# Transformer layer with retention, MoBA attention and top-4 mixture of experts

A Trainium2 kernel in raw Bass, and a series of changes to it. Each change is traced through the code, then its result is given.

The kernel runs one layer over 256 tokens: RMS norm, twelve input projection chunks, retention and MoBA heads, an output projection, then a router with 32 experts taken in rounds of 64 slots and a final norm. The sync block streams weights into `ring`, a buffer of 24 slots of 1 MiB that is refilled in pairs. The tensor block issues all matmuls and transposes into the eight banks of `PS`, while the scalar and vector blocks move results out and compute activations, softmax and norms. Each block is its own instruction stream, and explicit semaphores order them: loads add 16 to a semaphore, compute instructions add 1. `chunk_used` counts the weight chunks that the tensor block has consumed, and the sync block waits on it before it overwrites a slot that held a chunk.

## The inputs

The reference program's inputs, by name, type and shape:

~~~text
x: float32 [1, 256, 1024]
norm1_w: float32 [1, 1024]
w_in: float32 [1, 1024, 3072]
ret_norm_w: float32 [1, 512]
w_out: float32 [1, 1024, 1024]
norm2_w: float32 [1, 1024]
w_router: float32 [1, 1024, 32]
b_router: float32 [1, 32]
w1: float32 [1, 32, 1024, 2048]
b1: float32 [1, 32, 2048]
w2: float32 [1, 32, 1024, 1024]
b2: float32 [1, 32, 1024]
final_norm_w: float32 [1024]
~~~

## The kernel

This version passes the check below. Parts that the changes do not touch are left out, as marked.

~~~python
import concourse.bass as bass
from concourse import mybir
from contextlib import ExitStack
F32 = mybir.dt.float32
BF16 = mybir.dt.bfloat16
I32 = mybir.dt.int32
ALU = mybir.AluOpType
ACT = mybir.ActivationFunctionType
AX = mybir.AxisListType
P = 128
SEQ = 256
T = SEQ // P
D = 1024
C = D // P
RET_HEADS, RET_DK, RET_DV = 4, 64, 128
MOBA_HEADS, MOBA_DH, MOBA_ROPE = 8, 64, 16
D_IN = 3072
E = 32
TOPK = 4
F = 1024
SLOTS = 64
ROUNDS = SEQ // SLOTS
BANK = 512
LIMIT, ALPHA = 7.0, 1.702
RMS_EPS, GN_EPS = 1e-5, 1e-6
SLOTS_1M = 24
SLOT_COLS = 2048
PAIRS = SLOTS_1M // 2
WIN_COLS = SLOT_COLS // C
WIN_CHUNKS = D_IN // WIN_COLS
WOUT_CHUNKS = C // 2
HEAD_CHUNKS = WIN_CHUNKS + WOUT_CHUNKS
W1_CHUNKS = C // 2
W2_CHUNKS = C // 4
STEP_CHUNKS = W1_CHUNKS + W2_CHUNKS
ROUND_CHUNKS = E * STEP_CHUNKS
PEEL = 7
UNROLL = 12
ITERS = (E - PEEL - 1) // UNROLL
TURNS = UNROLL * STEP_CHUNKS // PAIRS
LAST = E - 1
BIAS_STEP = 3
assert PEEL + ITERS * UNROLL + 1 == E and TURNS * PAIRS == UNROLL * STEP_CHUNKS
SENTINEL = 3.0e38
LT_BANK, LOGIT_BANK = (3, 0), (1, 4)
WARM_TOPK, WARM_PLACE = 24, 16
WARM_X, WARM_WIN = 26, 12
DGE_SCRATCH = 1024
RQ, RK, RV, RG, MQ, MK, MV = 0, 256, 512, 1024, 1536, 2048, 2560
CHUNK_COL = [MQ, MK, MQ + 256, MK + 256, MV, MV + 256, RQ, RK, RV, RV + 256, RG, RG + 256]
FIRST_ORDER = [0, 1, 2, 3, 4, 5, 10, 11, 6, 8, 7, 9]
WOUT_ORDER = [2, 3, 0, 1]
KEPT_PARTS = [("ident", P), ("slot", 2 * SLOTS), ("row", E)]
HEAD_PARTS = [("before", P), ("causal", P), ("decay", RET_HEADS * SEQ), ("ret_cos", T * RET_DK), ("ret_sin", T * RET_DK),
              ("moba_cos", T * MOBA_ROPE), ("moba_sin", T * MOBA_ROPE)]
KEPT_COLS = sum(n for _, n in KEPT_PARTS)
HEAD_COLS = sum(n for _, n in HEAD_PARTS)
LATE_PARTS = [("wr", C * E), ("logits", T * (E + TOPK)), ("marked", T * (E + TOPK)), ("expl", T * E), ("brb", E)]
def col(e):
    return slice(e, e + 1) if isinstance(e, int) else bass.ds(e, 1)
def half_cols(half):
    return slice(half * BANK, (half + 1) * BANK)
def local_expert(i, j):
    return i * UNROLL + j
def step_chunks(j):
    return W1_CHUNKS if j == 0 else W2_CHUNKS if j == E else STEP_CHUNKS
def down_chunk(j, k):
    return k if j == E else k - W1_CHUNKS
def place_in_stream(j, k):
    return k if j == 0 else j * STEP_CHUNKS - W2_CHUNKS + k
def pair_of(j, k):
    return place_in_stream(j, k) % PAIRS
def pair_count(r, i, j, k):
    g = place_in_stream(j, k)
    per_round = len(range(g % PAIRS, ROUND_CHUNKS, PAIRS))
    return 16 * (r * per_round + i * TURNS + (g // PAIRS + 1))
def layer_kernel(nc, x, norm1_w, w_in, ret_norm_w, w_out, norm2_w, w_router, b_router,
                 w1, b1, w2, b2, final_norm_w, consts, out):
    x_v = x.rearrange("b (t p) d -> p (b t) d", p=P)
    out_v = out.rearrange("b (t p) d -> p (b t) d", p=P)
    win_v = w_in.rearrange("l (c p) n -> p (l c) n", p=P)
# ... lines 82 to 85 left out
    with ctx:
        def sb(name, shape, dt=F32):
            return ctx.enter_context(nc.sbuf_tensor(name, shape, dt))
        def sem(name):
            return ctx.enter_context(nc.semaphore(name))
        ctx.enter_context(nc.allow_non_contiguous_dma(reason="norm weights, one element per partition and tile"))
        PS = ctx.enter_context(nc.psum_tensor("PS", [P, 8 * BANK], F32))
        def bank(b, n=1):
            return PS[:, b * BANK:(b + n) * BANK]
        ring = sb("ring", [P, SLOTS_1M, SLOT_COLS])
        cst = sb("cst", [P, KEPT_COLS])
        resid = sb("resid", [P, T, D])
        work = sb("work", [P, 12 * SEQ + 5 * SEQ])
        nat_flat = ring[:, HEAD_CHUNKS:HEAD_CHUNKS + 3, :].rearrange("p s n -> p (s n)")
        nat = nat_flat.rearrange("p (t n) -> p t n", t=T)
        mixT = ring[:, HEAD_CHUNKS + 3, :].rearrange("p (c n) -> p c n", c=C)
        hT = ring[:, HEAD_CHUNKS + 4, :].rearrange("p (t c n) -> p t c n", t=T, c=C)
        head_cst = ring[:, HEAD_CHUNKS + 5, 0:HEAD_COLS]
        late = sb("late", [P, BANK])
        n1w = sb("n1w", [P, C])
        n2w = sb("n2w", [P, C])
        stat = sb("stat", [P, 64])
        gn_rstd = sb("gn_rstd", [P, T * RET_HEADS])
# ... lines 109 to 117 left out
        for name, n in KEPT_PARTS:
            c_at[name] = cst[:, at:at + n]
            at += n
        at = 0
        for name, n in HEAD_PARTS:
            c_at[name] = head_cst[:, at:at + n]
            at += n
        at = 0
# ... lines 126 to 128 left out
        ident, before, causal = (c_at[n] for n in ("ident", "before", "causal"))
        wr = c_at["wr"].rearrange("p (c e) -> p c e", c=C)
        logits = c_at["logits"].rearrange("p (t e) -> p t e", t=T)
        marked = c_at["marked"].rearrange("p (t e) -> p t e", t=T)
        expl = c_at["expl"].rearrange("p (t e) -> p t e", t=T)
        brb = c_at["brb"]
        bn = c_at["expl"][:, 0:T * RET_HEADS * 6].rearrange("p (g s) -> p g s", s=6)
        gn = c_at["expl"][:, T * RET_HEADS * 6:T * RET_HEADS * 8].rearrange("p (g s) -> p g s", s=2)
        resid_v = resid[:, :, :].rearrange("p t (q i s) -> p t q s i", q=C // 2, s=2)
        def x_cols(t, c):
            return resid_v[:, t, c // 2, c % 2, :]
        decay = c_at["decay"].rearrange("p (h n) -> p h n", h=RET_HEADS)
        slot_id = c_at["slot"]
        row_id = c_at["row"]
        ret_cos = c_at["ret_cos"].rearrange("p (t d) -> p t d", t=T)
        ret_sin = c_at["ret_sin"].rearrange("p (t d) -> p t d", t=T)
        moba_cos = c_at["moba_cos"].rearrange("p (t d) -> p t d", t=T)
        moba_sin = c_at["moba_sin"].rearrange("p (t d) -> p t d", t=T)
        qkT = work[:, 0:12 * SEQ].rearrange("p (i n) -> p i n", n=SEQ)
        prob = work[:, 3072:3840].rearrange("p (s n) -> p s n", s=2)
        n1_rows = work[0:C, 3072:3200]
        probT = ring[:, HEAD_CHUNKS + 6, 0:768].rearrange("p (s n) -> p s n", s=2)
        decayed = prob
        retw = ring[:, HEAD_CHUNKS + 6, 768:1280]
        ret = nat[:, :, RQ:RQ + 512]
        h2T = work[:, 0:2048].rearrange("p (t c n) -> p t c n", t=T, c=C)
        lT = work[:, 3072:3328].rearrange("p (t n) -> p t n", t=T)
        b1_sb = work[0:2 * E, 3328:4352]
        b2_sb = work[2 * E:3 * E, 3328:4352]
        dump = work[:, 2048:2048 + D]
        dump_end = work[:, 1280:1280 + D]
        fnw = ring[:, 2 * (ROUND_CHUNKS % PAIRS), 0:D]
        gh = work[:, 0:512].rearrange("p (c s) -> p c s", c=C)
        pick = work[:, 512:640].rearrange("p (t s) -> p t s", t=T)
        pickg = work[:, 640:896].rearrange("p (t s) -> p t s", t=T)
        putb = work[:, 896:1152]
        bsel = work[0:2 * E, 1152:1216]
        g_sb = work[:, 1280:1792]
        a_sb = work[:, 1792:2304]
        s_sb = work[:, 2304:2816]
        aT = work[:, 2816:3328].rearrange("p (c n) -> p c n", c=4)
        gx = g_sb
        y_sb = late[:, :]
        scr = sb("scr", [P, 256])
        gsig = nat[:, :, MK:MK + 512]
        gatesT = scr[2 * E:3 * E, 0:SEQ]
        head_full = [sem(f"head_full{s}") for s in range(HEAD_CHUNKS)]
        pair_full = [sem(f"pair_full{d}") for d in range(PAIRS)]
        chunk_used = sem("chunk_used")
        x_in = [sem(f"x_in{k}") for k in range(T + 1)]
        cst_in = sem("cst_in")
        ident_in = sem("ident_in")
        n1w_in = sem("n1w_in")
        n1wT_done = sem("n1wT_done")
        win0_in = sem("win0_in")
        small_in = sem("small_in")
        fnw_in = sem("fnw_in")
        warm_w_ready = sem("warm_w_ready")
        warm = sem("warm")
        retw_in = sem("retw_in")
        gated = sem("gated")
        late_in = sem("late_in")
        out_done = sem("out_done")
# ... lines 192 to 195 left out
        xT_done = sem("xT_done")
        hT_ready = sem("hT_ready")
        nat_ready = sem("nat_ready")
        roped = sem("roped")
# ... lines 200 to 259 left out
        out_ready = sem("out_ready")
        def run_experts(eng, step, r):
            for j in range(PEEL):
                step(r, 0, j)
            with eng.Fori(0, ITERS) as i:
                for j in range(PEEL, PEEL + UNROLL):
                    step(r, i, j)
            step(r, 0, LAST)
            step(r, 0, E)
        def up_done(j, n):
            return n * STEP_CHUNKS + (HEAD_CHUNKS + (W1_CHUNKS if j == 0 else W1_CHUNKS - W2_CHUNKS))
        def down_done(j, n):
            return n * STEP_CHUNKS + (HEAD_CHUNKS + (0 if j == E else W1_CHUNKS))
        block = ctx.enter_context(nc.Block())
        @block.sync
        def _(sp):
            def load_win(j, c0, c1, done):
                dst = ring[:, j, :].rearrange("p (c n) -> p c n", c=C)
                cols = slice(CHUNK_COL[j], CHUNK_COL[j] + WIN_COLS)
                sp.dma_start(dst[:, c0:c1, :], win_v[:, c0:c1, cols]).then_inc(done, 16)
            for half in range(2):
                sp.dma_start(resid[:, 0, half_cols(half)], x_v[:, 0, half_cols(half)]).then_inc(x_in[half], 16)
            load_win(0, 0, C // 2, win0_in)
            sp.dma_start(resid[:, 1, :], x_v[:, 1, :]).then_inc(x_in[2], 16)
            load_win(0, C // 2, C, head_full[0])
            load_win(1, 0, C, head_full[1])
            sp.dma_start(head_cst, consts[:, KEPT_COLS:]).then_inc(cst_in, 16)
            for j in range(2, WIN_CHUNKS):
                load_win(j, 0, C, head_full[j])
            for j, pair in enumerate(WOUT_ORDER):
                s = WIN_CHUNKS + j
                dst = ring[:, s, :].rearrange("p (c n) -> p c n", c=2)
                sp.dma_start(dst, wout_v[:, 2 * pair:2 * pair + 2, :]).then_inc(head_full[s], 16)
            sp.dma_start(cst[:, P:], consts[:, P:KEPT_COLS]).then_inc(small_in, 16)
            for q in range(C // 2):
                sp.dma_start(n2w[:, 2 * q:2 * q + 2], norm2_w[0, 2 * q * P:2 * (q + 1) * P]
                             .rearrange("(p s) -> p s", s=2)).then_inc(small_in, 16)
            sp.dma_start(retw, ret_norm_w.broadcast_to([P, 512])).then_inc(retw_in, 16)
            sp.dma_start(brb, b_router.broadcast_to([P, E])).then_inc(small_in, 16)
            sp.dma_start(wr.rearrange("p (q s) n -> p q (s n)", s=2),
                         w_router.rearrange("l (q p s) n -> p (l q) (s n)", p=P, s=2)).then_inc(small_in, 16)
            def load(r, i, j, k):
                e, d = local_expert(i, j), pair_of(j, k)
                dst = ring[:, 2 * d:2 * d + 2, :].rearrange("p a n -> p (a n)")
                if j < E and k < W1_CHUNKS:
                    sp.dma_start(dst, w1_v[e, k, :, :]).then_inc(pair_full[d], 16)
                else:
                    sp.dma_start(dst, w2_v[e - 1, down_chunk(j, k), :, :]).then_inc(pair_full[d], 16)
            for g in FIRST_ORDER:
                if g == 10:
                    sp.wait_ge(decayed_ready, RET_HEADS)
                    sp.wait_ge(chunk_used, WIN_CHUNKS)
                elif g == 11:
                    sp.wait_ge(probT_ready, MOBA_HEADS)
# ... lines 314 to 321 left out
                else:
                    sp.wait_ge(chunk_used, min(2 * g + 2, HEAD_CHUNKS))
                if g < W1_CHUNKS:
                    load(0, 0, 0, g)
                else:
                    load(0, 0, 1 + (g - W1_CHUNKS) // STEP_CHUNKS, (g - W1_CHUNKS) % STEP_CHUNKS)
            def step_loads(r, i, j):
                for k in range(step_chunks(j)):
                    g = place_in_stream(j, k)
                    if g < PAIRS:
                        if isinstance(r, int):
                            continue
                        sp.wait_ge(chunk_used, r * ROUND_CHUNKS + HEAD_CHUNKS)
                    else:
                        sp.wait_ge(chunk_used, r * ROUND_CHUNKS + i * (UNROLL * STEP_CHUNKS)
                                   + (HEAD_CHUNKS + g - PAIRS + 1))
                    load(r, i, j, k)
            run_experts(sp, step_loads, 0)
            sp.wait_ge(most_ready, 1)
            most_v = sp.value_load(most_i[0:1, 0:1], min_val=0, max_val=SEQ)
            with sp.If(most_v > SLOTS):
                with sp.Fori(1, ROUNDS) as r:
                    run_experts(sp, step_loads, r)
                sp.wait_ge(chunk_used, ROUNDS * ROUND_CHUNKS + HEAD_CHUNKS)
            sp.wait_ge(chunk_used, ROUND_CHUNKS + HEAD_CHUNKS - PAIRS + 1)
            sp.dma_start(fnw, final_norm_w.rearrange("(a n) -> a n", a=1).broadcast_to([P, D])).then_inc(fnw_in, 16)
            for k in range(2 * T):
                t, cols = k // 2, half_cols(k % 2)
                sp.wait_ge(out_ready, k + 1)
                sp.dma_start(out_v[:, t, cols], resid[:, t, cols]).then_inc(out_done, 16)
            sp.wait_ge(out_done, 16 * 2 * T)
        @block.scalar
        def _(act):
            act.dma_start(ident, consts[:, 0:P]).then_inc(ident_in, 16)
            act.dma_start(n1_rows, norm1_w.rearrange("l (c p) -> (l c) p", p=P)).then_inc(n1w_in, 16)
            act.wait_ge(warm, 1)
            nc.scalar.activation(stat[:, 63:64], stat[:, 62:63], ACT.Sqrt)
            for t in range(T):
                if t == 0:
                    act.wait_ge(x_in[0], 16)
                act.wait_ge(x_in[t + 1], 16)
                if t:
                    act.wait_ge(sumsq_ready, t)
                nc.scalar.activation(work[:, 0:D], resid[:, t, :], ACT.Square, scale=1.0 / 32.0,
                                     accum_out=stat[:, t:t + 1]).then_inc(sumsq_ready, 1)
            act.wait_ge(var_ready, 1)
            nc.scalar.activation(stat[:, 4:6], stat[:, 2:4], ACT.Sqrt).then_inc(std_ready, 1)
            def take_proj(j):
                act.wait_ge(chunk_used, j + 1)
                c0 = CHUNK_COL[j]
                for t in range(T):
                    ins = nc.scalar.activation(nat[:, t, c0:c0 + WIN_COLS],
                                               bank(4 + j % 2)[:, t * WIN_COLS:(t + 1) * WIN_COLS], ACT.Copy,
                                               scale=stat[:, 6 + t:7 + t])
                ins.then_inc(nat_ready, 1)
            def exps(g):
                for h in (2 * g, 2 * g + 1):
                    act.wait_ge(negmax_ready, h + 1)
                    for t, (a, b) in enumerate(((0, P), (P, 3 * P))):
                        nc.scalar.activation(prob[:, h % 2, a:b], prob[:, h % 2, a:b], ACT.Exp,
                                             bias=stat[:, 8 + 2 * (h % 2) + t:9 + 2 * (h % 2) + t],
                                             scale=MOBA_DH ** -0.5,
                                             accum_out=stat[:, 12 + 2 * (h % 2) + t:13 + 2 * (h % 2) + t]
                                             ).then_inc(exp_ready, 1)
# ... lines 386 to 403 left out
            for t in range(T):
# ... lines 405 to 410 left out
                act.wait_ge(sumsq_ready, T + t)
                nc.scalar.activation(dump, resid[:, t, :], ACT.Square, scale=1.0 / 32.0,
                                     accum_out=stat[:, t:t + 1]).then_inc(sumsq_ready, 1)
                act.wait_ge(var_ready, 2 + t)
# ... lines 415 to 419 left out
            def take_rows(n):
                act.wait_ge(sig_ready, n)
                act.wait_ge(glin_ready, n)
                act.wait_ge(rows_done, n)
                nc.scalar.activation(gx, bank(4), ACT.Copy).then_inc(rows_ready, 1)
            def expert_act(r, i, j):
                n = r * E + local_expert(i, j)
                if j < E:
                    act.wait_ge(gate_ready, n + 1)
                    nc.scalar.activation(s_sb, g_sb, ACT.Sigmoid, scale=ALPHA).then_inc(sig_ready, 1)
                if j < LAST:
                    take_rows(n + 1)
                if j > 0:
                    act.wait_ge(chunk_used, down_done(j, n))
                    nc.scalar.activation(y_sb, bank(5), ACT.Copy).then_inc(y_ready, 1)
                if j < E:
# ... lines 436 to 446 left out
            def final_std(t):
                act.wait_ge(var_ready, 4 + t)
                nc.scalar.activation(stat[:, 4 + t:5 + t], stat[:, 2 + t:3 + t], ACT.Sqrt).then_inc(std_ready, 1)
# ... lines 450 to 457 left out
        def _(dve):
            steps = [0]
            def link(ins):
                steps[0] += 1
                ins.then_inc(dve_step, 1)
                dve.wait_ge(dve_step, steps[0])
# ... lines 464 to 466 left out
            def w_cols(w, c0):
                return w[:, c0:c0 + 4].unsqueeze(2).broadcast_to([P, 4, P])
            dve.wait_ge(n1wT_done, 1)
            link(nc.vector.tensor_copy(n1w[:, :], bank(6)[:, 0:C]))
            for b in range(4):
                t, c0 = b // 2, 4 * (b % 2)
                dve.wait_ge(xT_done, b + 1)
                nc.vector.tensor_tensor(hT[:, t, c0:c0 + 4, :], bank(b).rearrange("p (c n) -> p c n", c=4),
                                        w_cols(n1w, c0), ALU.mult).then_inc(hT_ready, 1)
            dve.wait_ge(sumsq_ready, T)
            nc.vector.tensor_scalar(stat[:, 2:4], stat[:, 0:2], RMS_EPS, None, ALU.add).then_inc(var_ready, 1)
            dve.wait_ge(std_ready, 1)
            nc.vector.reciprocal(stat[:, 6:8], stat[:, 4:6]).then_inc(rstd_ready, 1)
            dve.wait_ge(cst_in, 16)
            nc.vector.tensor_copy(before_w[:, :], before)
            rotations = [0]
# ... lines 483 to 494 left out
                    def table(tab, a, b):
                        return tab[:, t, a:b].unsqueeze(1).broadcast_to([P, heads, b - a])
# ... lines 497 to 504 left out
            def take_qkT(i, tile):
                dve.wait_ge(qkT_done, i + 1)
                nc.vector.tensor_copy(qkT[:, tile:tile + 2, :],
                                      bank(6).rearrange("p (i n) -> p i n", i=2)).then_inc(qkT_ready, 1)
# ... lines 509 to 524 left out
            def normalise(g):
                for h in (2 * g, 2 * g + 1):
                    dve.wait_ge(exp_ready, 2 * h + 2)
                    if h >= 2:
                        dve.wait_ge(prob_ready, h - 1)
                    r = stat[:, 28 + 2 * (h % 2):30 + 2 * (h % 2)]
                    link(nc.vector.reciprocal(r, stat[:, 12 + 2 * (h % 2):14 + 2 * (h % 2)]))
                    nc.vector.tensor_scalar(prob[:, h % 2, 0:P], prob[:, h % 2, 0:P], r[:, 0:1], None, ALU.mult)
                    nc.vector.tensor_scalar(prob[:, h % 2, P:3 * P], prob[:, h % 2, P:3 * P], r[:, 1:2], None,
                                            ALU.mult).then_inc(prob_ready, 1)
            def take_probT(g):
                for h in (2 * g, 2 * g + 1):
                    dve.wait_ge(probT_done, h + 1)
                    nc.vector.tensor_copy(probT[:, h % 2, :], bank(2 if h % 2 == 0 else 7)[:, 0:3 * P]
                                          ).then_inc(probT_ready, 1)
            def take_pv(g):
                dve.wait_ge(pv_done, g + 1)
                nc.vector.tensor_copy(mixT[:, 4 + g, :], bank(3)[:, 0:SEQ]).then_inc(pv_taken, 1)
# ... lines 543 to 570 left out
            for h in range(RET_HEADS):
# ... lines 572 to 576 left out
                nc.vector.tensor_tensor(decayed[:, h % 2, SEQ:SEQ + P], s[:, SEQ:SEQ + P], decay[:, h, 0:P],
                                        ALU.mult).then_inc(decayed_ready, 1)
            dve.wait_ge(retw_in, 16)
            dve.wait_ge(nat_ready, WIN_CHUNKS)
            dve.wait_ge(siglu_ready, T)
# ... lines 582 to 607 left out
            for i in range(2):
                dve.wait_ge(retT_done, i + 1)
                nc.vector.tensor_copy(mixT[:, 2 * i:2 * i + 2, :],
                                      bank(4 + i).rearrange("p (i n) -> p i n", i=2)).then_inc(retT_ready, 1)
            dve.wait_ge(small_in, 16 * (C // 2 + 3))
            nc.vector.tensor_tensor(wr, wr, n2w[:, :].unsqueeze(2).broadcast_to([P, C, E]),
                                    ALU.mult).then_inc(wr_ready, 1)
            def rms_var(t):
                dve.wait_ge(sumsq_ready, T + t + 1)
                nc.vector.tensor_scalar(stat[:, 2 + t:3 + t], stat[:, t:t + 1], RMS_EPS, None,
                                        ALU.add).then_inc(var_ready, 1)
            def rms_reciprocal(t):
                dve.wait_ge(std_ready, 2 + t)
                return nc.vector.reciprocal(stat[:, 6 + t:7 + t], stat[:, 4 + t:5 + t])
            def take_lT(t):
                dve.wait_ge(lT_done, t + 1)
                nc.vector.tensor_copy(lT[:, t, :], bank(LT_BANK[t])[:, 0:P]).then_inc(lT_ready, 1)
            dve.wait_ge(wout_done, 1)
            nc.vector.tensor_tensor(resid[:, 0, :], resid[:, 0, :], bank(2, 2), ALU.add).then_inc(x2_ready, 1)
            rms_var(0)
            rms_reciprocal(0)
            dve.wait_ge(chunk_used, HEAD_CHUNKS)
            nc.vector.tensor_tensor(resid[:, 1, :], resid[:, 1, :], bank(6, 2), ALU.add).then_inc(x2_ready, 1)
            for b in range(2):
                dve.wait_ge(h2T_done, b + 3)
# ... lines 633 to 659 left out
            def make_pick(e):
                for t in range(T):
                    ins = nc.vector.tensor_scalar(pick[:, t, :], slot_id[:, 0:SLOTS], place[:, t, col(e)],
                                                  stat[:, 6 + t:7 + t], ALU.is_equal, ALU.mult)
                ins.then_inc(pick_ready, 1)
            def make_pickg(e):
                for t in range(T):
                    ins = nc.vector.tensor_scalar(pickg[:, t, :], slot_id, place[:, t, col(e)], gates[:, t, col(e)],
                                                  ALU.is_equal, ALU.mult)
                ins.then_inc(pickg_ready, 1)
            def make_bsel(e):
                nc.vector.tensor_copy(bsel, row_id[0:2 * E, col(e)].broadcast_to([2 * E, SLOTS])
                                      ).then_inc(bsel_ready, 1)
            def take_gather(n):
                dve.wait_ge(gather_done, n)
                nc.vector.tensor_tensor(gh.rearrange("p (h c) s -> p h c s", h=2),
                                        bank(4).rearrange("p (c h s) -> p h c s", c=4, h=2),
                                        n2w[:, :].rearrange("p (h c) -> p h c", h=2).unsqueeze(3)
                                        .broadcast_to([P, 2, 4, SLOTS]), ALU.mult).then_inc(gh_ready, 1)
            def take_put(n):
                dve.wait_ge(put_done, n)
                nc.vector.tensor_copy(putb, bank(4)[:, 0:SEQ]).then_inc(put_ready, 1)
            def expert_dve(r, i, j):
# ... lines 683 to 687 left out
                if j < LAST:
# ... lines 689 to 692 left out
                    make_pick(e + 1)
                dve.wait_ge(chunk_used, up_done(j, n))
                nc.vector.tensor_scalar(g_sb, bank(0), LIMIT, None, ALU.min).then_inc(gate_ready, 1)
                nc.vector.tensor_scalar(a_sb, bank(1), LIMIT, -LIMIT, ALU.min, ALU.max).then_inc(lin_ready, 1)
                dve.wait_ge(gate_ready, n + 1)
                dve.wait_ge(lin_ready, n + 1)
                nc.vector.scalar_tensor_tensor(a_sb, a_sb, 1.0, g_sb, ALU.add, ALU.mult).then_inc(glin_ready, 1)
                dve.wait_ge(glin_ready, n + 1)
                dve.wait_ge(sig_ready, n + 1)
                nc.vector.tensor_tensor(a_sb, a_sb, s_sb, ALU.mult).then_inc(act_ready, 1)
                if j < LAST:
                    take_gather(n + 1)
                take_put(n + 1)
            def softmax(t):
                dve.wait_ge(topexp_ready, t + 1)
                link(nc.vector.scalar_tensor_tensor(gates[:, t, 0:E], marked[:, t, 0:E], SENTINEL, expl[:, t, :],
                                                    ALU.is_equal, ALU.mult))
                link(nc.vector.reduce_sum(stat[:, 24 + t:25 + t], gates[:, t, 0:E], AX.X))
                link(nc.vector.reciprocal(stat[:, 26 + t:27 + t], stat[:, 24 + t:25 + t]))
                link(nc.vector.tensor_scalar(gates[:, t, 0:E], gates[:, t, 0:E], stat[:, 26 + t:27 + t], None, ALU.mult))
            def take_gather0(half):
                dve.wait_ge(gather0_done, half + 1)
                return nc.vector.tensor_tensor(gh[:, 4 * half:4 * half + 4, :],
                                               bank(4 + half)[:, 0:4 * SLOTS].rearrange("p (c s) -> p c s", c=4),
                                               n2w[:, 4 * half:4 * half + 4].unsqueeze(2).broadcast_to([P, 4, SLOTS]),
                                               ALU.mult)
# ... lines 719 to 743 left out
            def final_var(t):
                dve.wait_ge(sumsq_ready, 2 * T + 2 * t + 2)
                nc.vector.tensor_scalar(stat[:, 2 + t:3 + t], stat[:, 32 + 2 * t:33 + 2 * t], RMS_EPS,
                                        stat[:, 33 + 2 * t:34 + 2 * t], ALU.add, ALU.add).then_inc(var_ready, 1)
            def final_reciprocal(t):
                dve.wait_ge(std_ready, 4 + t)
                link(nc.vector.reciprocal(stat[:, 6 + t:7 + t], stat[:, 4 + t:5 + t]))
            def final_norm(t, half):
                cols = half_cols(half)
                nc.vector.scalar_tensor_tensor(resid[:, t, cols], resid[:, t, cols], stat[:, 6 + t:7 + t],
                                               fnw[:, cols], ALU.mult, ALU.mult).then_inc(out_ready, 1)
            dve.wait_ge(pick_ready, E)
            for k in range(2 * T):
                t, half = k // 2, k % 2
                dve.wait_ge(combined, 4 * E - 3 + k)
                nc.vector.tensor_tensor(resid[:, t, half_cols(half)], resid[:, t, half_cols(half)],
                                        bank(2 + 4 * t + half), ALU.add).then_inc(final_ready, 1)
                if k == 2:
# ... lines 762 to 771 left out
        def _(pe):
            mm = nc.tensor.matmul
            def keep_warm(times):
                for _ in range(times):
                    mm(bank(5)[:, 0:P], ones_w[:, :], ones_w[:, :], start=True, stop=True)
            pe.wait_ge(warm_w_ready, 1)
            keep_warm(WARM_X)
            pe.wait_ge(ident_in, 16)
            def transpose_x(t, half):
                pe.wait_ge(x_in[half if t == 0 else 2], 16)
                for c in range(4):
                    cols = slice((4 * half + c) * P, (4 * half + c + 1) * P)
                    last = nc.tensor.transpose(bank(2 * t + half)[:, c * P:(c + 1) * P], resid[:, t, cols], ident)
                last.then_inc(xT_done, 1)
            transpose_x(0, 0)
            pe.wait_ge(n1w_in, 16)
            nc.tensor.transpose(bank(6)[:, 0:C], n1_rows, ident[0:C, 0:C]).then_inc(n1wT_done, 1)
            transpose_x(0, 1)
            keep_warm(WARM_WIN)
            def project_part(j, t, c0, c1):
                w = ring[:, j, :].rearrange("p (c n) -> p c n", c=C)
                for c in range(c0, c1):
                    last = mm(bank(4 + j % 2)[:, t * WIN_COLS:(t + 1) * WIN_COLS], hT[:, t, c, :], w[:, c, :],
                              start=(c == 0), stop=(c == C - 1))
                return last
            def project(j):
                pe.wait_ge(head_full[j], 16)
                if j >= 2:
                    pe.wait_ge(nat_ready, j - 1)
                for t in range(T):
                    last = project_part(j, t, 0, C)
                last.then_inc(chunk_used, 1)
            def project_first():
                pe.wait_ge(win0_in, 16)
                pe.wait_ge(hT_ready, 1)
                project_part(0, 0, 0, C // 2)
                for half in range(2):
                    transpose_x(1, half)
                pe.wait_ge(head_full[0], 16)
                pe.wait_ge(hT_ready, 2)
                project_part(0, 0, C // 2, C)
                pe.wait_ge(hT_ready, 4)
                project_part(0, 1, 0, C).then_inc(chunk_used, 1)
            def transpose_qk(i, j, nr):
                pe.wait_ge(roped, nr)
                if i:
                    pe.wait_ge(qkT_ready, i)
                for a in range(2):
                    for t in range(T):
                        last = nc.tensor.transpose(bank(6)[:, a * SEQ + t * P:a * SEQ + (t + 1) * P],
                                                   nat[:, t, CHUNK_COL[j] + a * P:CHUNK_COL[j] + (a + 1) * P], ident)
                last.then_inc(qkT_done, 1)
            def scores(g):
                pair = (2 * g, 2 * g + 1)
                rows = [slice(0, 64), slice(64, 128)]
                if g:
                    pe.wait_ge(masked, 2 * g)
                for h in pair:
                    q, k = qkT[rows[h % 2], 4 + h // 2, :], qkT[rows[h % 2], 8 + h // 2, :]
                    mm(bank(h % 2)[:, 0:P], q[:, 0:P], k[:, 0:P], start=True, stop=True)
                for h in pair:
                    q, k = qkT[rows[h % 2], 4 + h // 2, :], qkT[rows[h % 2], 8 + h // 2, :]
                    mm(bank(h % 2)[:, P:3 * P], q[:, P:SEQ], k, start=True, stop=True).then_inc(score_done, 1)
            def transpose_prob(g):
                for h in (2 * g, 2 * g + 1):
                    pe.wait_ge(prob_ready, h + 1)
                    for b in range(3):
                        last = nc.tensor.transpose(bank(2 if h % 2 == 0 else 7)[:, b * P:(b + 1) * P],
                                                   prob[:, h % 2, b * P:(b + 1) * P], ident)
                    last.then_inc(probT_done, 1)
            def prob_v(g):
# ... lines 843 to 846 left out
                for a, b, key, block, first, end in ((0, P, 0, 0, True, True), (P, SEQ, 0, 1, True, False),
                                                     (P, SEQ, 1, 2, False, True)):
                    for h in (2 * g, 2 * g + 1):
                        v = nat[:, key, MV + h * MOBA_DH:MV + (h + 1) * MOBA_DH]
                        last = mm(bank(3)[64 * (h % 2):64 * (h % 2) + 64, a:b], v,
                                  probT[:, h % 2, block * P:(block + 1) * P], start=first, stop=end)
                last.then_inc(pv_done, 1)
            def ret_scores(g):
                if g:
                    pe.wait_ge(decayed_ready, 2 * g)
                for h in (2 * g, 2 * g + 1):
                    r = slice(64 * (h % 2), 64 * (h % 2) + 64)
                    mm(bank(6 + h % 2)[:, 0:SEQ], qkT[r, 2 + h // 2, 0:P], qkT[r, h // 2, :], start=True, stop=True)
                for h in (2 * g, 2 * g + 1):
                    r = slice(64 * (h % 2), 64 * (h % 2) + 64)
                    mm(bank(6 + h % 2)[:, SEQ:SEQ + P], qkT[r, 2 + h // 2, P:SEQ], qkT[r, h // 2, P:SEQ],
                       start=True, stop=True).then_inc(rscore_done, 1)
            def ret_v(h):
                pe.wait_ge(decayed_ready, h + 1)
                cols = slice(h * RET_DV, (h + 1) * RET_DV)
                v = nat[:, :, RV + h * RET_DV:RV + (h + 1) * RET_DV]
                mm(bank(0)[:, cols], decayed[:, h % 2, 0:P], v[:, 0, :], start=True, stop=True)
                mm(bank(1)[:, cols], decayed[:, h % 2, P:2 * P], v[:, 0, :], start=True, stop=False)
                mm(bank(1)[:, cols], decayed[:, h % 2, 2 * P:3 * P], v[:, 1, :], start=False,
                   stop=True).then_inc(ret_done, 1)
            project_first()
            project(1)
            transpose_qk(0, 0, 1)
            project(2)
            transpose_qk(1, 1, 2)
            project(3)
            transpose_qk(2, 2, 3)
            project(4)
            transpose_qk(3, 3, 4)
            project(5)
            pe.wait_ge(qkT_ready, 4)
            scores(0)
            project(6)
            transpose_prob(0)
            scores(1)
            project(7)
            transpose_qk(4, 6, 5)
            prob_v(0)
            transpose_prob(1)
            scores(2)
            project(8)
            transpose_qk(5, 7, 6)
            prob_v(1)
            transpose_prob(2)
            scores(3)
            project(9)
            prob_v(2)
            transpose_prob(3)
            project(10)
            prob_v(3)
            pe.wait_ge(qkT_ready, 6)
            pe.wait_ge(probT_ready, MOBA_HEADS)
            ret_scores(0)
            project(11)
            pe.wait_ge(masked, MOBA_HEADS)
            ret_v(0)
            ret_v(1)
            ret_scores(1)
            def wout(s, c, t):
                w = ring[:, WIN_CHUNKS + s, :].rearrange("p (c n) -> p c n", c=2)
                for j in range(2):
                    last = mm(bank(2 + 4 * t + j), mixT[:, c, t * P:(t + 1) * P], w[:, c % 2, j * BANK:(j + 1) * BANK],
                              start=(c == 4), stop=(c == 3))
                return last
# ... lines 916 to 926 left out
            for s, pair in enumerate(WOUT_ORDER[0:2]):
                pe.wait_ge(head_full[WIN_CHUNKS + s], 16)
                for c in (2 * pair, 2 * pair + 1):
                    for t in range(T):
# ... lines 931 to 933 left out
                        if s == 0 and c % 2 == 0 and t == 0:
                            ret_v(2)
                            ret_v(3)
                last.then_inc(chunk_used, 1)
            pe.wait_ge(retT_ready, 2)
            for s in (2, 3):
                pe.wait_ge(head_full[WIN_CHUNKS + s], 16)
            for t in range(T):
                for s in (2, 3):
                    for c in (2 * WOUT_ORDER[s], 2 * WOUT_ORDER[s] + 1):
                        last = wout(s, c, t)
                    if t == T - 1:
                        last.then_inc(chunk_used, 1)
                if t == 0:
                    last.then_inc(wout_done, 1)
# ... lines 949 to 963 left out
            for t in range(T):
                pe.wait_ge(lT_ready, t + 1)
                mm(bank(LOGIT_BANK[t])[:, 0:E], lT[:, t, :], row_id, start=True, stop=True).then_inc(logits_done, 1)
            keep_warm(WARM_TOPK)
            pe.wait_ge(member_ready, 1)
# ... lines 969 to 971 left out
            mm(bank(2)[:, 2 * E:3 * E], ones_w[:, :], member[:, 0, :], start=True, stop=False)
            mm(bank(2)[:, 2 * E:3 * E], ones_w[:, :], member[:, 1, :], start=False, stop=True).then_inc(prefix_done, 1)
            keep_warm(WARM_PLACE)
            def put_transposes(n):
                pe.wait_ge(pickg_ready, n)
                for t in range(T):
                    last = nc.tensor.transpose(bank(4)[:, t * P:(t + 1) * P], pickg[:, t, :], ident)
                last.then_inc(put_done, 1)
            def gather_tile(out, c):
                for t in range(T):
                    last = mm(out, x_cols(t, c), pick[:, t, :], start=(t == 0), stop=(t == T - 1))
                return last
            def gather_rows(n):
                pe.wait_ge(pick_ready, n + 1)
                for t in range(T):
                    for half in range(2):
                        last = mm(bank(4)[64 * half:64 * half + 64, :], pick[:, t, :], resid[:, t, half_cols(half)],
                                  start=(t == 0), stop=(t == T - 1))
                last.then_inc(rows_done, 1)
            def bias(n):
                pe.wait_ge(bsel_ready, n + 1)
                for v in range(2):
                    for half in range(2):
                        last = mm(bank(v)[64 * half:64 * half + 64, :], bsel[v * E:(v + 1) * E, :],
                                  b1_sb[v * E:(v + 1) * E, half * BANK:(half + 1) * BANK], start=True, stop=False)
                last.then_inc(bias_done, 1)
            def turn_rows(n):
                pe.wait_ge(rows_ready, n)
                gx_v = gx.rearrange("p (q i s) -> p q s i", q=2, s=2)
                for c in range(4):
                    last = nc.tensor.transpose(bank(4)[:, c * P:(c + 1) * P], gx_v[:, c // 2, c % 2, :], ident)
                last.then_inc(gather_done, 1)
            def combine(n, start=False):
                for t in range(T):
                    for half in range(2):
                        rows = slice(64 * half, 64 * half + 64)
                        last = mm(bank(2 + 4 * t + half), putb[rows, t * P:(t + 1) * P], y_sb[rows, :],
                                  start=start, stop=False, skip_group_check=True)
                        last.then_inc(combined, 1)
            def up(r, i, j, first):
                for q in range(W1_CHUNKS):
# ... lines 1013 to 1017 left out
                    for c in (2 * q, 2 * q + 1):
                        for v in range(2):
                            for half in range(2):
                                last = mm(bank(v)[64 * half:64 * half + 64, :], gh[:, c, :],
                                          ring[:, 2 * d + c % 2, v * F + half * BANK:v * F + (half + 1) * BANK],
                                          start=False, stop=(c == C - 1))
                    last.then_inc(chunk_used, 1)
            def down(r, i, j):
                for k in range(step_chunks(j) - W2_CHUNKS, step_chunks(j)):
                    d, h = pair_of(j, k), down_chunk(j, k)
                    pe.wait_ge(pair_full[d], pair_count(r, i, j, k))
                    for c in range(4):
                        for half in range(2):
                            cols = (c % 2) * D + half * BANK
                            last = mm(bank(5)[64 * half:64 * half + 64, :], aT[:, c, 64 * h:64 * h + 64],
                                      ring[:, 2 * d + c // 2, cols:cols + BANK],
                                      start=(h == 0 and c == 0), stop=(h == 1 and c == 3))
                    last.then_inc(chunk_used, 1)
            def expert_pe(r, i, j):
                n = r * E + local_expert(i, j)
# ... lines 1038 to 1077 left out
            def transpose_gates():
                pe.wait_ge(most_ready, 1)
                for t in range(T):
                    last = nc.tensor.transpose(bank(7)[0:E, t * P:(t + 1) * P], gates[:, t, 0:E], ident)
                last.then_inc(gatesT_done, 1)
            def add_down_bias():
                pe.wait_ge(gatesT_ready, 1)
                for t in range(T):
                    for half in range(2):
                        mm(bank(2 + 4 * t + half), gatesT[:, t * P:(t + 1) * P], b2_sb[:, half * BANK:(half + 1) * BANK],
                           start=False, stop=False, skip_group_check=True)
# ... lines 1089 to 1105 left out
def constants():
# ... lines 1107 to 1117 left out
    part["slot"] = np.tile(np.arange(SLOTS), (P, 2))
# ... lines 1119 to 1127 left out
_INS = ["x", "norm1_w", "w_in", "ret_norm_w", "w_out", "norm2_w", "w_router", "b_router",
        "w1", "b1", "w2", "b2", "final_norm_w"]
def kernel(**inputs):
# ... lines 1131 to 1135 left out
    for name, a in [(n, inputs[n]) for n in _INS] + [("consts", constants())]:
        a = np.ascontiguousarray(a)
        arrays[f"in_{name}"] = a
        args.append(nc.dram_tensor(f"in_{name}", a.shape, mybir.dt.from_np(a.dtype), kind="ExternalInput").ap())
    args.append(nc.dram_tensor("out_0", (1, SEQ, D), F32, kind="ExternalOutput").ap())
# ... lines 1141 to 1144 left out
~~~

## The check

Each version is built for the chip and then run in the instruction-level simulator with its race detector on. The run must end, and the outputs must be finite and agree with the reference within bounds. A version can fail by a data race (a PSUM bank conflict among them), a semaphore race, a deadlock, NaN or inf, wrong values, a read of memory that it has not written, or a refusal by the build. The simulator fills memory that was never written with NaN and refuses most reads of bytes that still belong to an earlier tile.

## Change 1, to the kernel above

~~~diff
--- before.py
+++ after.py
@@ -44,7 +44,7 @@
 SENTINEL = 3.0e38
 LT_BANK, LOGIT_BANK = (3, 0), (1, 4)
 WARM_TOPK, WARM_PLACE = 24, 16
-WARM_X, WARM_WIN = 26, 12
+WARM_X, WARM_WIN = 24, 6
 DGE_SCRATCH = 1024
 RQ, RK, RV, RG, MQ, MK, MV = 0, 256, 512, 1024, 1536, 2048, 2560
 CHUNK_COL = [MQ, MK, MQ + 256, MK + 256, MV, MV + 256, RQ, RK, RV, RV + 256, RG, RG + 256]
@@ -278,9 +278,9 @@
                 cols = slice(CHUNK_COL[j], CHUNK_COL[j] + WIN_COLS)
                 sp.dma_start(dst[:, c0:c1, :], win_v[:, c0:c1, cols]).then_inc(done, 16)
             for half in range(2):
-                sp.dma_start(resid[:, 0, half_cols(half)], x_v[:, 0, half_cols(half)]).then_inc(x_in[half], 16)
+                sp.dma_start(resid[:, 0, half_cols(half)], x_v[:, 0, half_cols(half)]).then_inc(x_in[0], 16)
             load_win(0, 0, C // 2, win0_in)
-            sp.dma_start(resid[:, 1, :], x_v[:, 1, :]).then_inc(x_in[2], 16)
+            sp.dma_start(resid[:, 1, :], x_v[:, 1, :]).then_inc(x_in[1], 16)
             load_win(0, C // 2, C, head_full[0])
             load_win(1, 0, C, head_full[1])
             sp.dma_start(head_cst, consts[:, KEPT_COLS:]).then_inc(cst_in, 16)
~~~

The change lowers WARM_X and WARM_WIN, makes both half loads of resid[:, 0, :] increment x_in[0], and makes the load of resid[:, 1, :] increment x_in[1]. Two things are to be checked: whether every x_in entry that the scalar block and transpose_x wait on reaches 16, and whether a wait for 16 on x_in[0] means that the columns read after it have landed.

`x_in` has T + 1 = 3 entries. The two half loads of tile 0 now add 16 each to `x_in[0]`, which ends at 32. The load of `resid[:, 1, :]` brings `x_in[1]` to 16, and none of the three x loads raises `x_in[2]`. Two waits still name it: `act.wait_ge(x_in[t + 1], 16)` at t = 1, and the wait in `transpose_x(1, half)`. Neither can pass, so the diff holds a deadlock. In both blocks these waits stand behind a wait on `x_in[0]`, which is met first.

In the scalar block that earlier wait is `act.wait_ge(x_in[0], 16)`. Both half loads are in flight with no wait between them, and each contributes 16, so either one can supply the value. The Trainium skill's DMA page states that when two DMAs in flight share a semaphore, early completions of the second can fill the count of the first. A value of 16 therefore identifies neither columns 0 to 511 nor 512 to 1023. `Square` reads all 1024, and the next wait, on `x_in[1]`, now speaks of tile 1. The wait on `x_in[0]` is a semaphore race.

Verdict: it fails with a semaphore race.

Result: the version failed with a semaphore race.

~~~text
SemaphoreRace: Activation (I-1624) waits for semaphore $129 x_in0 >= 16, which can be met by SP (I-52) (incremented it to 16) and also by SP (I-53) (incremented it to 32): on hardware the wait may pass after either.
~~~

## Change 2, to the kernel above

~~~diff
--- before.py
+++ after.py
@@ -44,7 +44,7 @@
 SENTINEL = 3.0e38
 LT_BANK, LOGIT_BANK = (3, 0), (1, 4)
 WARM_TOPK, WARM_PLACE = 24, 16
-WARM_X, WARM_WIN = 26, 12
+WARM_X, WARM_WIN = 24, 6
 DGE_SCRATCH = 1024
 RQ, RK, RV, RG, MQ, MK, MV = 0, 256, 512, 1024, 1536, 2048, 2560
 CHUNK_COL = [MQ, MK, MQ + 256, MK + 256, MV, MV + 256, RQ, RK, RV, RV + 256, RG, RG + 256]
~~~

The change lowers WARM_X from 26 to 24 and WARM_WIN from 12 to 6, so that keep_warm issues fewer matmuls before the first projection. Two things are to be checked: whether the waits on ident_in, x_in, n1w_in and win0_in order every later read without relying on the time those matmuls took, and whether no reader or semaphore count depends on what keep_warm writes to bank(5).

`keep_warm(WARM_X)` stands before `pe.wait_ge(ident_in, 16)`, and `keep_warm(WARM_WIN)` after `transpose_x(0, 1)`. Fewer trips bring the tensor block to its waits sooner, and each wait is on a semaphore value. `transpose_x` waits on `x_in[0]`, `x_in[1]` or `x_in[2]`, and the transpose of `n1_rows` waits on `n1w_in`. `project_first` waits on `win0_in` for c = 0 to 3, on `head_full[0]` for c = 4 to 7, and on `hT_ready` at 1, 2 and 4. One load raises each of these DMA semaphores to 16, so 16 means that its data has landed. None of these reads leans on elapsed time.

`keep_warm` writes `bank(5)[:, 0:P]` with `start=True, stop=True` and no `then_inc`, so its trip count enters no semaphore. `project_first` accumulates in `bank(4)`. `project(1)` is next to use `bank(5)`, and its c = 0 matmuls carry `start=True` on columns 0:256 and 256:512, overwriting the warm values. The Trainium skill's TensorE page states that matmuls complete in program order. `take_proj(1)` reads the bank only after `chunk_used` reaches 2.

Verdict: it passes the check.

Result: the version passed the check.

## Change 3, to the kernel above

~~~diff
--- before.py
+++ after.py
@@ -798,20 +798,14 @@
                 pe.wait_ge(head_full[j], 16)
                 if j >= 2:
                     pe.wait_ge(nat_ready, j - 1)
+                w = ring[:, j, :].rearrange("p (c n) -> p c n", c=C)
                 for t in range(T):
-                    last = project_part(j, t, 0, C)
+                    if j == 0:
+                        pe.wait_ge(hT_ready, 2 * t + 2)
+                    for c in range(C):
+                        last = mm(bank(4 + j % 2)[:, t * WIN_COLS:(t + 1) * WIN_COLS], hT[:, t, c, :], w[:, c, :],
+                                  start=(c == 0), stop=(c == C - 1))
                 last.then_inc(chunk_used, 1)
-            def project_first():
-                pe.wait_ge(win0_in, 16)
-                pe.wait_ge(hT_ready, 1)
-                project_part(0, 0, 0, C // 2)
-                for half in range(2):
-                    transpose_x(1, half)
-                pe.wait_ge(head_full[0], 16)
-                pe.wait_ge(hT_ready, 2)
-                project_part(0, 0, C // 2, C)
-                pe.wait_ge(hT_ready, 4)
-                project_part(0, 1, 0, C).then_inc(chunk_used, 1)
             def transpose_qk(i, j, nr):
                 pe.wait_ge(roped, nr)
                 if i:
@@ -869,7 +863,7 @@
                 mm(bank(1)[:, cols], decayed[:, h % 2, P:2 * P], v[:, 0, :], start=True, stop=False)
                 mm(bank(1)[:, cols], decayed[:, h % 2, 2 * P:3 * P], v[:, 1, :], start=False,
                    stop=True).then_inc(ret_done, 1)
-            project_first()
+            project(0)
             project(1)
             transpose_qk(0, 0, 1)
             project(2)
~~~

The change removes project_first and runs chunk 0 through project(0), which waits on head_full[0] and, for each t, on hT_ready at 2 * t + 2. Two things are to be checked: whether the transposes of the second x tile are still issued so that xT_done and hT_ready reach 4, and whether both halves of ring[:, 0, :] have landed before project(0) reads them.

Before `project(0)` the tensor block calls `transpose_x(0, 0)` and `transpose_x(0, 1)`, which bring `xT_done` to 2. The calls `transpose_x(1, half)` stood inside `project_first` and left with it. The vector block waits `dve.wait_ge(xT_done, b + 1)`. It passes for b = 0 and 1, raising `hT_ready` to 2, and parks at b = 2, where it needs 3. `project(0)` passes t = 0 at 2 and parks at t = 1, where `2 * t + 2` is 4. So the tensor block waits for `hT_ready` 4, the vector block waits for `xT_done` 3, and only the parked tensor block makes transposes. The vector block's `var_ready` increment lies behind its parked wait, so the scalar block stops at `act.wait_ge(var_ready, 1)`.

`head_full[0]` is raised by the load of c = 4 to 7, and `project(0)` has no wait on `win0_in` for c = 0 to 3. Both loads go out on the sync queue, the c = 0 to 3 load first, over 128 partitions, hence 16 engines each. The Trainium skill's DMA page states that each engine's increment lands after that engine's earlier writes, so 16 covers both halves. The deadlock decides.

Verdict: it deadlocks.

Result: the version deadlocked.

~~~text
DeadlockException: Deadlock detected!
simulate(): machine quiescent with 53 timeline(s) still parked — deadlock:
  core 0 I-1630: parked on SemWait { wait: SyncWait { sync_type: semaphore, id: 146, ant_name: Some("var_ready"), wait_mode: sem_ge_imm, wait_value: Some(1), wait_reg: None }, receive_overhead_ns: 8 }
  core 0 I-1632: parked on DeviceAcquire { device: Engine { engine: Activation, component: WAIT_STAGE }, role: OTHER, parts: DeviceParts { mask: 65535, mode: 0 } }
  core 0 I-2427: parked on SemWait { wait: SyncWait { sync_type: semaphore, id: 149, ant_name: Some("xT_done"), wait_mode: sem_ge_imm, wait_value: Some(3), wait_reg: None }, receive_overhead_ns: 7 }
  core 0 I-2429: parked on DeviceAcquire { device: Engine { engine: DVE, component: WAIT_STAGE }, role: OTHER, parts: DeviceParts { mask: 65535, mode: 0 } }
[cut]
~~~
